# A change to a kernel

A Trainium2 kernel in Tile for eight cores. Each change is traced through the code before it is run; then its result is given, and at the end why.

## The inputs

From the reference program:

~~~python
D_MODEL = 1024
BATCH = 1
SEQ = 2048
DEPTH = 1
MEM_LEN = 256
ATT_WIDTH = D_MODEL // 2
HEAD_DIM = 64
N_ATT_HEADS = ATT_WIDTH // HEAD_DIM
CONV_WIDTH = D_MODEL - ATT_WIDTH
CONV_K = 3
DILATED_PATTERNS = ((128, 1), (512, 4), (2048, 16))
N_MEM_HEADS = 4
MEM_HEAD_DIM = D_MODEL // N_MEM_HEADS
D_FF = 4 * D_MODEL
NORM_EPS = 1e-6
NEG_INF = -1e30
IN_COLS = 3 * ATT_WIDTH + 3 * CONV_WIDTH
kernel_name = "hybrid_dilated_attn_shortconv_block"
_drawn_inputs = setup_float32
def setup_float32(seed: int = 0) -> dict:
    key = jax.random.key(0)
    ks = jax.random.split(key, 17)
    f32 = jnp.float32
    def dense(k, fan_in, shape, gain=1.0):
        return jax.random.normal(k, shape, f32) * (gain * fan_in ** -0.5)
    def gain(k, n):
        return 1.0 + 0.02 * jax.random.normal(k, (n,), f32)
    return {
        "x": jax.random.normal(ks[0], (BATCH, SEQ, D_MODEL), f32),
        "mem": jax.random.normal(ks[1], (BATCH, MEM_LEN, D_MODEL), f32),
        "g_mix": gain(ks[2], D_MODEL),
        "w_in": dense(ks[3], D_MODEL, (D_MODEL, IN_COLS)),
        "conv_w": dense(ks[4], CONV_K, (CONV_K, CONV_WIDTH)),
        "g_attn_out": gain(ks[5], ATT_WIDTH),
        "g_conv_out": gain(ks[6], CONV_WIDTH),
        "w_out": dense(ks[7], D_MODEL, (D_MODEL, D_MODEL), 0.5),
        "g_xattn": gain(ks[8], D_MODEL),
        "g_mem": gain(ks[9], D_MODEL),
        "w_q_mem": dense(ks[10], D_MODEL, (D_MODEL, D_MODEL)),
        "w_kv_mem": dense(ks[11], D_MODEL, (D_MODEL, 2 * D_MODEL)),
        "w_o_mem": dense(ks[12], D_MODEL, (D_MODEL, D_MODEL), 0.5),
        "g_mlp": gain(ks[13], D_MODEL),
        "w_up": dense(ks[14], D_MODEL, (D_MODEL, D_FF)),
        "w_down": dense(ks[15], D_FF, (D_FF, D_MODEL), 0.5),
        "g_final": gain(ks[16], D_MODEL),
    }
def setup_float32(seed=0):
    import zlib
    import numpy as np
    out = dict(_drawn_inputs(seed))
    spreads = {}
    factors = {'g_mix': 3.424,
     'g_attn_out': 8.0,
     'g_conv_out': 8.0,
     'g_xattn': 8.0,
     'g_mem': 8.0,
     'g_mlp': 4.941,
     'g_final': 2.866}
    for name, (base, spread) in spreads.items():
        noise = np.random.default_rng([zlib.crc32(name.encode()), seed]).standard_normal(out[name].shape)
        drawn = base * np.exp(spread * noise) if base else spread * noise
        out[name] = __import__('jax').numpy.asarray(drawn.astype(out[name].dtype))
    for name, factor in factors.items():
        out[name] = (out[name] * factor).astype(out[name].dtype)
    return out
def setup_inputs():
    return {k: jnp.asarray(v).astype(jnp.bfloat16) for k, v in setup_float32(0).items()}
~~~

## The kernel

This version passes the check below.

~~~python
import concourse.bass as bass
from concourse import mybir
from concourse.libnrt import PhysicalAddress
from concourse.replica_groups import get_dma_mask_from_physical, logical_to_physical_core_id
bf = mybir.dt.bfloat16
f32 = mybir.dt.float32
hf = mybir.dt.float16
PRE = 1.0 / 16
LN16 = 2.772588722239781
LN8 = 2.0794415416798357
A = mybir.ActivationFunctionType
Op = mybir.AluOpType
AX = mybir.AxisListType
CORES = ("core_a", "core_b", "hbm")
GROUPS = [list(range(8))]
EPS = 1e-6
NEG = -1e30
BIG = 3e38
KB = 1024
def to_root(tc, cc, sems, dsts, srcs):
    for arm in tc.SwitchCoreId([mybir.EngineType.Pool], n=256):
        rank = arm.logical % 8
        root = arm.logical - rank
        total = 0
        for r in range(8):
            here = logical_to_physical_core_id(root + r, arm.node_id_4)
            there = logical_to_physical_core_id(root, arm.node_id_4)
            mask = get_dma_mask_from_physical(here, there)
            total += bin(mask).count("1")
            if r == rank:
                to = PhysicalAddress.from_phys(there)
                for sem, dst, src in zip(sems, dsts, srcs):
                    cc.remote_dma(dst[:, r, :], src, remote_sem=sem, pid=to.pnc, routing_id=to.rid,
                                  dma_engine_mask=mask)
        if rank == 0:
            for sem, dst in zip(sems, dsts):
                cc.wait_inc(sem, total, acquire=[dst])
def input_shard_spec():
    return {"x": (None, CORES, None), "w_kv_mem": (None, CORES)}
def kernel(tc, ins, outs):
    nc = tc.nc
    V, S, G = nc.vector, nc.scalar, nc.gpsimd
    with (
        tc.sbuf_pool(name="wp", bufs=1) as wp,
        tc.sbuf_pool(name="el", bufs=1) as el,
        tc.sbuf_pool(name="sb", bufs=1) as sb,
        tc.psum_pool(name="mm", bufs=4) as pm,
        tc.psum_pool(name="oo", bufs=2) as pa,
        tc.psum_pool(name="cv", bufs=2) as pc,
        tc.tile_pool(name="dr", bufs=1, space=bass.MemoryType.DRAM) as dr,
    ):
        def mmt(shape=(128, 512), dt=f32):
            return pm.tile(list(shape), dt, name="mm", tag="mm")
        def att(shape=(128, 512), dt=f32):
            return pa.tile(list(shape), dt, name="oo", tag="oo")
        def cvt(shape=(128, 512), dt=f32):
            return pc.tile(list(shape), dt, name="cv", tag="cv")
        def gate(dma, inst):
            tc.add_manual_dep(dma.ins, inst.ins.name,
                              mybir.DependencyInfo(mybir.DependencyClass.Sync, mybir.DependencyReason.DATA),
                              reason="pace")
        class Ordered:
            on = False
            def matmul(self, *a, **k):
                i = nc.tensor.matmul(*a, **k)
                return tc.keep_in_program_order(i) if self.on else i
            def transpose(self, *a, **k):
                i = nc.tensor.transpose(*a, **k)
                return tc.keep_in_program_order(i) if self.on else i
        T = Ordered()
        S.preload_act_table_set("natural_log_exp_and_others")
        xn = [el.tile([128, 1024], bf, name=f"xn{t}", offset=t * 2 * KB) for t in range(2)]
        gmx = sb.tile([8, 128], bf, name="gmx")
        gst = sb.tile([40, 128], bf, name="gst")
        ga = sb.tile([128, 4], bf, name="ga")
        nc.sync.dma_start(out=xn[0][:], in_=ins["x"][0, 0:128, :])
        nc.scalar.dma_start(out=gmx[:], in_=ins["g_mix"].rearrange("(a b) -> a b", b=128))
        nc.scalar.dma_start(out=xn[1][:], in_=ins["x"][0, 128:256, :])
        def load_win(g, deps=(None, None)):
            w = wp.tile([128, 8, 512], bf, name=f"win{g}", offset=g * 8 * KB)
            for h in range(2):
                d = nc.sync.dma_start(out=w[:, h * 4:(h + 1) * 4, :],
                                      in_=ins["w_in"].rearrange("(k p) n -> p k n", p=128)[:, h * 4:(h + 1) * 4, g * 512:(g + 1) * 512])
                if deps[h] is not None:
                    gate(d, deps[h])
            return w
        win = [load_win(0), load_win(1)]
        nc.sync.dma_start(out=gst[0:8, :], in_=ins["g_xattn"].rearrange("(a b) -> a b", b=128))
        nc.sync.dma_start(out=gst[8:16, :], in_=ins["g_mlp"].rearrange("(a b) -> a b", b=128))
        nc.sync.dma_start(out=gst[16:24, :], in_=ins["g_mem"].rearrange("(a b) -> a b", b=128))
        nc.sync.dma_start(out=gst[24:28, :], in_=ins["g_conv_out"].rearrange("(a b) -> a b", b=128))
        nc.sync.dma_start(out=gst[28:40, :], in_=ins["conv_w"].rearrange("t (a b) -> (t a) b", b=128))
        nc.sync.dma_start(out=ga[:], in_=ins["g_attn_out"].rearrange("(m c) -> m c", c=4))
        win.append(load_win(2))
        mn = [el.tile([128, 1024], bf, name=f"mn{t}", offset=(4 + t * 2) * KB) for t in range(2)]
        wkv = wp.tile([128, 8, 256], bf, name="wkv", offset=20 * KB)
        ident = sb.tile([128, 128], bf, name="ident")
        G.memset(ident[:], 0.0)
        G.affine_select(out=ident[:], in_=ident[:], pattern=[[-1, 128]], compare_op=Op.not_equal,
                        fill=1.0, base=0, channel_multiplier=1)
        ones = sb.tile([128, 128], bf, name="ones")
        V.memset(ones[:], 1.0)
        wrm = sb.tile([128, 512], bf, name="wrm")
        V.memset(wrm[:], 0.0)
        epsc = sb.tile([128, 1], f32, name="epsc")
        V.memset(epsc[:], EPS)
        ln16 = sb.tile([128, 3], f32, name="ln16")
        V.memset(ln16[:, 0:1], LN16)
        V.memset(ln16[:, 1:2], LN16 - LN8)
        V.memset(ln16[:, 2:3], 2 * LN16)
        identh = sb.tile([128, 128], hf, name="identh")
        V.tensor_copy(identh[:], ident[:])
        warm = mmt()
        for _ in range(9):
            T.matmul(warm[:], ones[:], wrm[:], start=True, stop=True)
        mb = sb.tile([128, 256], f32, name="mb")
        G.memset(mb[:], 0.0)
        G.affine_select(out=mb[:, 0:128], in_=mb[:, 0:128], pattern=[[1, 128]],
                        compare_op=Op.is_ge, fill=NEG, base=0, channel_multiplier=-1)
        G.affine_select(out=mb[:, 128:256], in_=mb[:, 128:256], pattern=[[-1, 128]],
                        compare_op=Op.is_ge, fill=NEG, base=0, channel_multiplier=1)
        mb3 = sb.tile([128, 4, 128], bf, name="mb3")
        G.memset(mb3[:], 0.0)
        G.affine_select(out=mb3[:], in_=mb3[:], pattern=[[0, 4], [-1, 128]],
                        compare_op=Op.is_ge, fill=NEG, base=0, channel_multiplier=1)
        em = sb.tile([128, 2, 256], bf, name="em")
        G.memset(em[:], BIG)
        G.affine_select(out=em[:, :, 0:128], in_=em[:, :, 0:128], pattern=[[0, 2], [1, 128]],
                        compare_op=Op.is_ge, fill=0.0, base=0, channel_multiplier=-1)
        G.affine_select(out=em[:, :, 128:256], in_=em[:, :, 128:256], pattern=[[0, 2], [-1, 128]],
                        compare_op=Op.is_ge, fill=0.0, base=0, channel_multiplier=1)
        um = sb.tile([128, 4], bf, name="um")
        G.memset(um[:], 1.0)
        G.affine_select(out=um[:], in_=um[:], pattern=[[-32, 4]], compare_op=Op.is_ge, fill=0.0,
                        base=0, channel_multiplier=1)
        G.affine_select(out=um[:], in_=um[:], pattern=[[32, 4]], compare_op=Op.is_ge, fill=0.0,
                        base=31, channel_multiplier=-1)
        bm = sb.tile([128, 32], bf, name="bm")
        with nc.allow_low_precision("exact 0/1 sums"):
            V.tensor_reduce(out=bm[:], in_=ident[:].rearrange("p (u v) -> p v u", u=4), axis=AX.X, op=Op.add)
        hs = sb.tile([8, 128], hf, name="hs")
        G.memset(hs[:], 1.0)
        G.affine_select(out=hs[:], in_=hs[:], pattern=[[1, 128]], compare_op=Op.is_ge, fill=0.0,
                        base=0, channel_multiplier=-16)
        G.affine_select(out=hs[:], in_=hs[:], pattern=[[-1, 128]], compare_op=Op.is_ge, fill=0.0,
                        base=15, channel_multiplier=16)
        hsT = sb.tile([128, 8], bf, name="hsT")
        G.memset(hsT[:], 1.0)
        G.affine_select(out=hsT[:], in_=hsT[:], pattern=[[-16, 8]], compare_op=Op.is_ge, fill=0.0,
                        base=0, channel_multiplier=1)
        G.affine_select(out=hsT[:], in_=hsT[:], pattern=[[16, 8]], compare_op=Op.is_ge, fill=0.0,
                        base=15, channel_multiplier=-1)
        hm = sb.tile([128, 8, 2], f32, name="hm")
        V.memset(hm[:], 1.0)
        V.memset(hm[:, 0:1, :], 0.0)
        qa = wp.tile([128, 2048], hf, name="qa", offset=48 * KB)
        ka = wp.tile([128, 2048], hf, name="ka", offset=52 * KB)
        vT = wp.tile([64, 2048], hf, name="vT", offset=56 * KB)
        osr = wp.tile([65, 2048], hf, name="osr", offset=60 * KB)
        va = wp.tile([128, 3, 16, 65], hf, name="va", offset=112 * KB)
        kvall = wp.tile([128, 8, 2, 256], hf, name="kvall", offset=118 * KB + 256)
        R4 = qa[64:68, :].rearrange("p (n u j) -> p n u j", n=4, u=4)
        dg = sb.tile([128, 4, 128], hf, name="dg")
        V.memset(dg[64:68], 1.0)
        G.affine_select(out=dg[64:68], in_=dg[64:68], pattern=[[1, 4], [0, 128]], compare_op=Op.is_equal,
                        fill=0.0, base=0, channel_multiplier=-1)
        G.memset(qa[64:128, :], 0.0)
        V.memset(ka[64:128, :], 1.0)
        V.memset(va[:, :, :, 64:65], 1.0)
        gT = sb.tile([128, 48], f32, name="gT")
        tg = mmt((128, 1024), bf)
        T.transpose(tg[:, 0:8], gmx[:], ident[0:8, 0:8])
        V.tensor_scalar(gT[:, 0:8], tg[:, 0:8], PRE, None, op0=Op.mult)
        g_mix, g_xat, g_mlp, g_mem, g_cvo = (gT[:, 0:8], gT[:, 8:16], gT[:, 16:24], gT[:, 24:32], gT[:, 32:36])
        cw = gT[:, 36:48].rearrange("p (t c) -> p t c", t=3)
        def gb(g, a, b, n):
            return g[:, a:b].unsqueeze(2).to_broadcast([128, b - a, n])
        def bc(r, n):
            return r.unsqueeze(1).to_broadcast([r.shape[0], n, r.shape[1]])
        def rstd(name, sqt, nch, d, shape=256, pre=False, tag="rst"):
            ps = cvt()
            for k in range(nch):
                T.matmul(ps[:, 0:shape], ones[:], sqt[:, k, :], start=(k == 0), stop=(k == nch - 1))
            r = sb.tile([128, shape], f32, name=name, tag=tag, bufs=2 if tag == "rst" else 1)
            S.activation(r[:], ps[:, 0:shape], A.Ln, bias=epsc[:], scale=1.0 / d)
            if pre == 2:
                rq = sb.tile([128, shape], f32, name=name + "q")
                S.activation(rq[:], r[:], A.Exp, scale=-0.5, bias=ln16[:, 1:2])
                S.activation(r[:], r[:], A.Exp, scale=-0.5, bias=ln16[:, 0:1])
                return r, rq
            if pre:
                S.activation(r[:], r[:], A.Exp, scale=-0.5, bias=ln16[:, 0:1])
            else:
                S.activation(r[:], r[:], A.Exp, scale=-0.5)
            return r
        xg = sb.tile([128, 8, 258], hf, name="xg", tag="t1")
        sq = sb.tile([128, 8, 256], bf, name="sq", tag="t2")
        xT = sb.tile([128, 8, 256], bf, name="xT", tag="t4")
        tps = [cvt((128, 2, 256), bf), att((128, 2, 256), bf), cvt((128, 2, 256), bf), att((128, 2, 256), bf)]
        for j in range(4):
            for kk in range(2):
                for t in range(2):
                    k = 2 * j + kk
                    T.transpose(tps[j][:, kk, t * 128:(t + 1) * 128], xn[t][:, k * 128:(k + 1) * 128], ident[:])
            if j < 2:
                V.tensor_tensor(xg[:, 2 * j:2 * j + 2, 2:258], tps[j][:], gb(g_mix, 2 * j, 2 * j + 2, 256), op=Op.mult)
            else:
                for kk in range(2):
                    k = 2 * j + kk
                    S.activation(xg[:, k, 2:258], tps[j][:, kk, :], A.Copy, scale=g_mix[:, k:k + 1])
        for j in range(4):
            S.activation(sq[:, 2 * j:2 * j + 2, :], tps[j][:], A.Square)
            V.tensor_copy(xT[:, 2 * j:2 * j + 2, :], tps[j][:])
        hx = sb.tile([128, 8, 2], hf, name="hx")
        hall = sb.tile([128, 8, 8, 2], hf, name="hall")
        od = wp.tile([128, 4, 256], hf, name="od", offset=126 * KB + 256)
        dn = sb.tile([8, 256], hf, name="dn")
        col1 = tc.collective(replica_groups=GROUPS, shared_outs=[hall[:], qa[0:64, :], ka[0:64, :], vT[:], kvall[:], od[:], dn[:]], sems=6)
        cc = col1.__enter__()
        q1 = qa[:].rearrange("d (n p) -> d n p", n=16)
        k1 = ka[:].rearrange("d (n p) -> d n p", n=16)
        v1 = vT[:].rearrange("d (n p) -> d n p", n=16)
        q2 = qa[:].rearrange("d (n p r) -> d r n p", n=4, r=4)
        k2 = ka[:].rearrange("d (n p r) -> d r n p", n=4, r=4)
        v2 = vT[:].rearrange("d (n p r) -> d r n p", n=4, r=4)
        q3 = qa[:].rearrange("d (p r) -> d r p", r=16)
        k3 = ka[:].rearrange("d (p r) -> d r p", r=16)
        v3 = vT[:].rearrange("d (p r) -> d r p", r=16)
        emf = em[:].rearrange("p a b -> p (a b)")
        mx3 = sb.tile([128, 16], f32, name="mx3")
        nmx3 = sb.tile([128, 16], hf, name="nmx3")
        def widemax(t):
            ps = att((128, 4, 128))
            T.matmul(ps[:], ident[:], mb3[:], start=True, stop=False)
            for i in range(4):
                r = 4 * t + i
                T.matmul(ps[:, i, :], q3[:, r, :], k3[:, r, :], start=False, stop=(i == 3))
            tc.keep_in_program_order(V.tensor_reduce(out=mx3[:, 4 * t:4 * t + 4], in_=ps[:], axis=AX.X, op=Op.max))
            if t == 3:
                V.tensor_scalar(nmx3[:], mx3[:], -1.0, None, op0=Op.mult)
        T.on = True
        dsts, pace = [qa, ka, vT], {}
        memT = sb.tile([128, 8, 256], hf, name="memT", tag="t5")
        msq = sb.tile([128, 8, 256], bf, name="msq", tag="t2")
        def mem_transposes():
            for j in range(4):
                tp = cvt((128, 2, 256), bf) if j % 2 else att((128, 2, 256), bf)
                for kk in range(2):
                    for t in range(2):
                        k = 2 * j + kk
                        T.transpose(tp[:, kk, t * 128:(t + 1) * 128], mn[t][:, k * 128:(k + 1) * 128], ident[:])
                V.tensor_tensor(memT[:, 2 * j:2 * j + 2, :], tp[:], gb(g_mem, 2 * j, 2 * j + 2, 256), op=Op.mult)
                S.activation(msq[:, 2 * j:2 * j + 2, :], tp[:], A.Square)
        pid = V.partition_id()
        r2e = sb.tile([128, 258], f32, name="r2e")
        V.tensor_copy(r2e[:, 0:2], hm[:, bass.ds(pid, 1), :].rearrange("p o t -> p (o t)"))
        for g in range(3):
            if g == 2:
                for i in range(2):
                    cc.wait_inc(cc.sems[i], inc, acquire=[dsts[i][:]])
                cc.wait_inc(cc.sems[3], inc, acquire=[hall[:]])
            sr = el.tile([128, 4, 256], hf, name=f"src{g}", offset=(8 + g * 2) * KB)
            ps = [mmt((128, 2, 256)) for _ in range(2)]
            for k in range(8):
                wv = win[g][:, k, :].rearrange("p (m c) -> p c m", c=4)
                for c in range(4):
                    pace[g, k] = T.matmul(ps[c // 2][:, c % 2, :], wv[:, c, :], xg[:, k, 2:258],
                             start=(k == 0 and c % 2 == 0), stop=(k == 7 and c % 2 == 1), skip_group_check=True)
                if g == 0 and k == 6:
                    r1, r1q = rstd("r1", sq, 8, 1024, pre=2, tag="r1")
                if g == 2 and k == 2:
                    rm = rstd("rm", msq, 8, 1024)
                if g == 2 and k == 3:
                    V.tensor_tensor(r2e[:, 2:258], r1[:], r1[:], op=Op.mult)
                    tc.keep_in_program_order(V.tensor_copy(
                        xg[:, :, 0:2], hall[:, bass.ds((pid + 7) % 8, 1), :, :].rearrange("p o k t -> p (o k) t")))
                if g == 2 and k > 3:
                    widemax(k - 4)
            for j in range(2):
                V.tensor_tensor(sr[:, 2 * j:2 * j + 2, :], ps[j][:], bc((r1q if g == 0 else r1)[:], 2), op=Op.mult)
            inc = cc.remote_dma_broadcast_einops(
                dsts[g][0:64, :].rearrange("p (r t) -> p r t", r=8), sr[:],
                remote_sem=cc.sems[g], rearrange="R (S j) c t -> S (c j) R t")
            if g == 0:
                tg2 = att((128, 1024), bf)
                T.transpose(tg2[:, 0:40], gst[:], ident[0:40, 0:40])
                V.tensor_copy(gT[:, 8:48], tg2[:, 0:40])
                V.tensor_scalar(gT[:, 8:24], gT[:, 8:24], PRE, None, op0=Op.mult)
                V.tensor_tensor(hx[:], xg[:, :, 256:258], bc(r1[:, 254:256], 8), op=Op.mult)
                cc.remote_dma_broadcast_einops(hall[:], hx[:], remote_sem=cc.sems[3], repeat="R p k t -> S p R k t")
                for t in range(2):
                    gate(nc.sync.dma_start(out=mn[t][:], in_=ins["mem"][0, t * 128:(t + 1) * 128, :]), pace[0, 7])
            if g == 1:
                mem_transposes()
        cc.wait_inc(cc.sems[2], inc, acquire=[vT[:]])
        w_cg = load_win(4, (pace[1, 3], pace[2, 2]))
        w_xc = load_win(5, (pace[2, 2], pace[2, 4]))
        W = {}
        def loads():
            w_bg = load_win(3, (pace["m"], pace["m"]))
            wout = wp.tile([128, 8, 1024], bf, name="wout", offset=64 * KB)
            gate(nc.sync.dma_start(out=wkv[:], in_=ins["w_kv_mem"].rearrange("(k p) n -> p k n", p=128)), pace["m"])
            gate(nc.sync.dma_start(out=wout[:, 4:8, :],
                                   in_=ins["w_out"][512:1024].rearrange("(c p) n -> p c n", p=128)), pace["m"])
            gate(nc.sync.dma_start(out=wout[:, 0:4, :],
                                   in_=ins["w_out"][0:512].rearrange("(m c) n -> m c n", c=4)), pace["m"])
            wqm = wp.tile([128, 8, 1024], bf, name="wqm", offset=80 * KB)
            wom = wp.tile([128, 8, 1024], bf, name="wom", offset=96 * KB)
            for w, nm_ in ((wqm, "w_q_mem"), (wom, "w_o_mem")):
                for h in range(4):
                    gate(nc.sync.dma_start(out=w[:, 2 * h:2 * h + 2, :],
                                           in_=ins[nm_].rearrange("(k p) n -> p k n", p=128)[:, 2 * h:2 * h + 2, :]), pace["m"])
            W.update(bg=w_bg, out=wout, qm=wqm, om=wom)
        idv = identh[:].rearrange("p (n u s) -> p n s u", n=4, s=8)
        o12 = wp.tile([65, 1536], f32, name="o12", offset=0)
        o3s = wp.tile([65, 512], f32, name="o3s", offset=6 * KB)
        def maxpass(n):
            mx = sb.tile([128, 8], f32, name="mx", tag="mx", bufs=2)
            jk = el.tile([128, 256], f32, name="mjk", offset=15 * KB)
            for g in range(4):
                ps = mmt((128, 2, 256))
                los = []
                for i in range(2):
                    if g < 2:
                        b = 4 * n + 2 * g + i
                        q, c, p = q1[:, b, :], k1[:, b, :], k1[:, b - 1:b + 1, :]
                        lone = b == 0
                    else:
                        r = 2 * (g - 2) + i
                        q, c, p = q2[:, r, n, :], k2[:, r, n, :], k2[:, r, n - 1:n + 1, :]
                        lone = n == 0
                    lo = 128 if lone else 0
                    los.append(lo)
                    pace["m"] = T.matmul(ps[:, i, lo:256], q, c if lone else p, start=True, stop=True)
                for i, lo in enumerate(los):
                    V.tensor_tensor_reduce(jk[:, lo:256], ps[:, i, lo:256], mb[:, lo:256], 1.0, NEG, Op.add, Op.max,
                                           mx[:, 2 * g + i:2 * g + i + 1])
                if g < 3:
                    yield
            nmx = sb.tile([128, 8], hf, name="nmx", tag="nmx", bufs=2)
            V.tensor_scalar(nmx[:], mx[:], -1.0, None, op0=Op.mult)
            am = sb.tile([128, 4, 4], hf, name="am", tag="am", bufs=2)
            V.tensor_tensor(am[:], nmx[:, 4:8].unsqueeze(2).to_broadcast([128, 4, 4]),
                            um[:].unsqueeze(1).to_broadcast([128, 4, 4]), op=Op.mult)
            yield
            pt = mmt()
            T.matmul(pt[64:68, 0:128], nmx[:, 0:4], identh[:], start=True, stop=True)
            for r in range(4):
                T.matmul(pt[64:68, 128:256].rearrange("p (v r) -> p r v", r=4)[:, r, :], am[:, r, :], bm[:],
                         start=True, stop=True)
            for e in range(8):
                T.matmul(pt[64:68, 256 + e * 16:256 + (e + 1) * 16], idv[:, n, e, :], nmx3[:], start=True, stop=True)
            nm = sb.tile([128, 128], hf, name="nm", tag="nm", bufs=2)
            V.tensor_reduce(out=nm[64:68, :], in_=pt[64:68, 0:384].rearrange("p (a j) -> p j a", a=3), axis=AX.X, op=Op.min)
            V.tensor_tensor(R4[:, n], dg[64:68], bc(nm[64:68, :], 4), op=Op.mult)
            yield
        def exps(ps, width):
            pT = el.tile([128, 512], bf, name="pT", tag="pT", bufs=8, offset=0)
            S.activation(pT[:, 0:width], ps[:, 0:width], A.Exp)
            return pT
        def masks(pT, w, pool):
            if pool:
                G.affine_select(out=pT[:, 0:w].rearrange("p (a b) -> p a b", b=128)[:, 0::2, :],
                                in_=pT[:, 0:w].rearrange("p (a b) -> p a b", b=128)[:, 0::2, :],
                                pattern=[[0, (w // 128 + 1) // 2], [1, 128]], compare_op=Op.is_ge, fill=0.0, base=0,
                                channel_multiplier=-1)
                G.affine_select(out=pT[:, 0:w].rearrange("p (a b) -> p a b", b=128)[:, 1::2, :],
                                in_=pT[:, 0:w].rearrange("p (a b) -> p a b", b=128)[:, 1::2, :],
                                pattern=[[0, w // 256], [-1, 128]], compare_op=Op.is_ge, fill=0.0, base=0,
                                channel_multiplier=1)
            else:
                V.tensor_tensor(pT[:, 0:w], pT[:, 0:w], emf[:, 0:w], op=Op.min)
        def triangle(pT, pool):
            v = pT[:].rearrange("p (a b) -> p a b", a=4)
            if pool:
                G.affine_select(out=v, in_=v, pattern=[[0, 4], [1, 128]], compare_op=Op.is_ge, fill=0.0, base=0,
                                channel_multiplier=-1)
            else:
                V.tensor_tensor(v, v, em[:, 0:1, 0:128].to_broadcast([128, 4, 128]), op=Op.min)
        pending = []
        def flush(keep):
            while len(pending) > keep:
                pending.pop(0)()
        def span(n):
            st = {}
            def pv(dst, lhsT, rhs, last=False):
                if not st:
                    st["o"] = att()
                T.matmul(dst(st["o"]), lhsT, rhs, start="first" not in st, stop=last, skip_group_check=True)
                st["first"] = 1
            b0 = 4 * n
            def at(lo, w):
                return lambda o: o[0:65, lo:lo + w]
            def at2(r):
                return lambda o: o[0:65, :].rearrange("d (p r) -> d r p", r=4)[:, r, :]
            psA = mmt()
            for i in range(2):
                T.matmul(psA[:, i * 256:(i + 1) * 256], k1[:, b0 + i, :], q1[:, b0 + i:b0 + i + 2, :], start=True, stop=True)
            pA = exps(psA, 512)
            masks(pA, 512, True)
            def pvA():
                for i in range(2):
                    pv(at(i * 128, 256), va[:, 0, b0 + i, :], pA[:, i * 256:(i + 1) * 256])
            pending.append(pvA)
            yield
            psB = mmt()
            T.matmul(psB[:, 0:256], k1[:, b0 + 2, :], q1[:, b0 + 2:b0 + 4, :], start=True, stop=True)
            T.matmul(psB[:, 256:384], k1[:, b0 + 3, :], q1[:, b0 + 3, :], start=True, stop=True)
            wB = 384
            if n:
                wB = 512
                T.matmul(psB[:, 384:512], k1[:, b0 - 1, :], q1[:, b0, :], start=True, stop=True)
            pB = exps(psB, wB)
            masks(pB, wB, False)
            def pvB():
                pv(at(256, 256), va[:, 0, b0 + 2, :], pB[:, 0:256])
                pv(at(384, 128), va[:, 0, b0 + 3, :], pB[:, 256:384])
                if n:
                    pv(at(0, 128), va[:, 0, b0 - 1, :], pB[:, 384:512])
            pending.append(pvB)
            yield
            def done():
                if n < 3:
                    S.activation(o12[:, n * 512:(n + 1) * 512], st["o"][0:65, :], A.Copy)
                else:
                    V.tensor_tensor(osr[:, 1536:2048], st["o"][0:65, :], o3s[:], op=Op.add)
            if n == 0:
                ps = mmt()
                for r in range(4):
                    T.matmul(ps[:, r * 128:(r + 1) * 128], k2[:, r, 0, :], q2[:, r, 0, :], start=True, stop=True)
                pT = exps(ps, 512)
                triangle(pT, True)
                def pvC():
                    for r in range(4):
                        pv(at2(r), va[:, 1, r, :], pT[:, r * 128:(r + 1) * 128], last=(r == 3))
                    done()
                pending.append(pvC)
                yield
            else:
                for h in range(2):
                    ps = mmt()
                    for i in range(2):
                        r = 2 * h + i
                        T.matmul(ps[:, i * 256:i * 256 + 128], k2[:, r, n, :], q2[:, r, n, :], start=True, stop=True)
                        T.matmul(ps[:, i * 256 + 128:i * 256 + 256], k2[:, r, n - 1, :], q2[:, r, n, :], start=True, stop=True)
                    pT = exps(ps, 512)
                    masks(pT, 512, h == 0)
                    def pvC(h=h, pT=pT):
                        for i in range(2):
                            r = 2 * h + i
                            pv(at2(r), va[:, 1, 4 * n + r, :], pT[:, i * 256:i * 256 + 128])
                            pv(at2(r), va[:, 1, 4 * n - 4 + r, :], pT[:, i * 256 + 128:i * 256 + 256], last=(r == 3))
                        if h == 1:
                            done()
                    pending.append(pvC)
                    yield
        def wide(t):
            ps = mmt()
            for i in range(4):
                r = 4 * t + i
                T.matmul(ps[:, i * 128:(i + 1) * 128], k3[:, r, :], q3[:, r, :], start=True, stop=True)
            pT = exps(ps, 512)
            triangle(pT, t % 2 == 1)
            def pvW():
                o3 = att((128, 4, 128))
                for i in range(4):
                    T.matmul(o3[0:65, i, :], va[:, 2, 4 * t + i, :], pT[:, i * 128:(i + 1) * 128], start=True, stop=True)
                S.activation(o3s[:].rearrange("d (p r) -> d r p", r=16)[:, 4 * t:4 * t + 4, :], o3[0:65, :, 96:128], A.Copy)
                V.tensor_tensor(osr[:].rearrange("d (p r) -> d r p", r=16)[:, 4 * t:4 * t + 4, 0:96], o3[0:65, :, 0:96],
                                o12[:].rearrange("d (p r) -> d r p", r=16)[:, 4 * t:4 * t + 4, 0:96], op=Op.add)
            pending.append(pvW)
        merged = sb.tile([128, 8, 256], hf, name="merged", tag="t3")
        cnv = el.tile([128, 4, 256], f32, name="cnv", offset=16 * KB)
        cgs = wp.tile([128, 4, 258], f32, name="cgs", offset=8 * KB)
        u = wp.tile([128, 4, 258], hf, name="u", offset=13 * KB)
        dgw = wp.tile([128, 4, 3, 128], bf, name="dgw", offset=16 * KB)
        for c in range(4):
            for tap in range(3):
                tc.keep_in_program_order(G.tensor_scalar(dgw[:, c, tap, :], ident[:], cw[:, tap, c:c + 1], None, op0=Op.mult))
        csq = sb.tile([128, 8, 256], bf, name="csq", tag="t2")
        def conv():
            for c in range(4):
                pcg = cvt()
                for k in range(8):
                    T.matmul(pcg[:, 0:258], w_cg[:, k, c * 128:(c + 1) * 128], xg[:, k, :], start=(k == 0), stop=(k == 7))
                    yield
                S.activation(cgs[:, c, :], pcg[:, 0:258], A.Copy)
            for c in range(4):
                pxc = cvt()
                for k in range(8):
                    T.matmul(pxc[:, 0:258], w_xc[:, k, c * 128:(c + 1) * 128], xg[:, k, :], start=(k == 0), stop=(k == 7))
                    yield
                V.tensor_tensor(cgs[:, c, :], pxc[:, 0:258], cgs[:, c, :], op=Op.mult)
                G.tensor_tensor(u[:, c, :], cgs[:, c, :], r2e[:], op=Op.mult)
            for c in range(4):
                pbg = cvt()
                for k in range(8):
                    T.matmul(pbg[:, 0:256], W["bg"][:, k, c * 128:(c + 1) * 128], xg[:, k, 2:258], start=(k == 0), stop=(k == 7))
                    yield
                for tap in range(3):
                    T.matmul(pbg[:, 256:512], dgw[:, c, tap, :], u[:, c, tap:tap + 256], start=(tap == 0), stop=(tap == 2))
                yield
                bgs = sb.tile([128, 256], f32, name="bgs", tag="ct", bufs=1)
                S.activation(bgs[:], pbg[:, 0:256], A.Copy)
                V.tensor_tensor(cnv[:, c, :], pbg[:, 256:512], bgs[:], op=Op.mult)
                (V if c == 3 else G).tensor_tensor(cnv[:, c, :], cnv[:, c, :], r1[:], op=Op.mult)
                S.activation(csq[:, c, :], cnv[:, c, :], A.Square)
        cgen = conv()
        def fill(x):
            for _ in range(x):
                next(cgen, None)
        def vparts():
            for p, vv in enumerate((v1, v2, v3)):
                tp = att((128, 16, 64), hf)
                for b in range(16):
                    src = vv[:, b, :] if p != 1 else vv[:, b % 4, b // 4, :]
                    T.transpose(tp[:, b, :], src, identh[0:64, 0:64])
                S.activation(va[:, p, :, 0:64], tp[:], A.Copy)
                yield
        vgen = vparts()
        M = [maxpass(n) for n in range(4)]
        for g in range(4):
            next(M[0])
            fill(5)
            if g == 1:
                loads()
        next(vgen)
        for g in range(4):
            next(M[1])
            if g == 1:
                next(M[0])
            else:
                next(vgen, None)
            fill(5)
        ws = list(range(4))
        for n in range(4):
            sp = span(n)
            for g in range(4):
                next(sp, None)
                flush(2)
                if n < 2:
                    next(M[n + 2])
                if (n == 2 and g == 3) or (n == 3 and g < 3):
                    wide(ws.pop(0))
                if n < 3 and g == 1:
                    next(M[n + 1])
                fill(4)
        flush(0)
        for _ in cgen:
            pass
        rc = rstd("rc", csq, 4, 512)
        for c in range(4):
            V.scalar_tensor_tensor(merged[:, 4 + c, :], cnv[:, c, :], g_cvo[:, c:c + 1], rc[:],
                                   op0=Op.mult, op1=Op.mult)
        i1 = cc.remote_dma_broadcast_einops(dn[:], osr[64:65, :], remote_sem=cc.sems[5],
                                            rearrange="R o (S t) -> S (R o) t")
        i2 = cc.remote_dma_broadcast_einops(od[:], osr[0:64, :], remote_sem=cc.sems[5],
                                            rearrange="R (c j) (S t) -> S (R j) c t", sizes=dict(c=4))
        cc.wait_inc(cc.sems[5], i1 + i2, acquire=[od[:], dn[:]])
        pkv = cvt((128, 2, 256))
        for a in range(2):
            for k in range(8):
                T.matmul(pkv[:, a, :], wkv[:, k, a * 128:(a + 1) * 128], memT[:, k, :], start=(k == 0), stop=(k == 7))
        kvs = sb.tile([128, 2, 256], hf, name="kvs")
        V.tensor_tensor(kvs[:], pkv[:], bc(rm[:], 2), op=Op.mult)
        inc = cc.remote_dma_broadcast_einops(kvall[:], kvs[:], remote_sem=cc.sems[4], repeat="R p a m -> S p R a m")
        cc.wait_inc(cc.sems[4], inc, acquire=[kvall[:]])
        col1.__exit__(None, None, None)
        pw = [mmt((128, 2, 256)) for _ in range(4)]
        def wout_conv(o):
            for c in range(4, 8):
                T.matmul(pw[o // 2][:, o % 2, :], W["out"][:, c, o * 128:(o + 1) * 128], merged[:, c, :],
                         start=(c == 4 and o % 2 == 0), stop=False, skip_group_check=True)
        odq = sb.tile([128, 8, 256], bf, name="odq", tag="t2")
        rdl = sb.tile([8, 256], f32, name="rdl")
        rds = sb.tile([8, 256], f32, name="rds")
        rdh = sb.tile([8, 256], hf, name="rdh")
        S.activation(rdl[:], dn[:], A.Ln)
        S.activation(odq[:, 0:2, :], od[:, 0:2, :], A.Square)
        V.tensor_tensor(odq[:, 2:4, :], od[:, 2:4, :], od[:, 2:4, :], op=Op.mult)
        S.activation(rds[:], rdl[:], A.Exp, scale=-2.0)
        S.activation(rdh[:], rdl[:], A.Exp, scale=-1.0)
        psh = cvt()
        for c in range(4):
            T.matmul(psh[0:8, 0:256], hsT[:], odq[:, c, :], start=(c == 0), stop=(c == 3))
        T.matmul(psh[:, 256:512], hs[:], rdh[:], start=True, stop=True)
        at_ = el.tile([128, 4, 256], hf, name="at_", offset=10 * KB)
        ssh = sb.tile([8, 256], bf, name="ssh")
        V.tensor_tensor(ssh[:], psh[0:8, 0:256], rds[:], op=Op.mult)
        for j in range(2):
            fin = V.tensor_tensor(at_[:, 2 * j:2 * j + 2, :], od[:, 2 * j:2 * j + 2, :], bc(psh[:, 256:512], 2), op=Op.mult)
        gaf = sb.tile([128, 4], f32, name="gaf")
        tc.keep_in_program_order(V.tensor_copy(gaf[:], ga[:]))
        wup = []
        for g in range(8):
            w = wp.tile([128, 8, 512], bf, name=f"wup{g}", offset=g * 8 * KB)
            for h in range(2):
                d = nc.sync.dma_start(out=w[:, 4 * h:4 * h + 4, :],
                                  in_=ins["w_up"].rearrange("(k p) n -> p k n", p=128)[:, 4 * h:4 * h + 4, g * 512:(g + 1) * 512])
                gate(d, fin)
            wup.append(w)
        wdn = []
        for g in range(8):
            w = wp.tile([128, 4, 1024], bf, name=f"wdn{g}", offset=(64 + g * 8) * KB)
            for h in range(2):
                nc.sync.dma_start(out=w[:, 2 * h:2 * h + 2, :],
                                  in_=ins["w_down"].rearrange("(k p) n -> p k n", p=128)[:, 4 * g + 2 * h:4 * g + 2 * h + 2, :])
            wdn.append(w)
        gfb = sb.tile([128, 1024], bf, name="gfb")
        nc.sync.dma_start(out=gfb[:], in_=ins["g_final"][:].partition_broadcast(128))
        for o in range(3):
            wout_conv(o)
        pra = cvt()
        T.matmul(pra[:, 0:256], ones[0:8, :], ssh[:], start=True, stop=True)
        ra = sb.tile([128, 256], f32, name="ra")
        S.activation(ra[:], pra[:, 0:256], A.Ln, bias=epsc[:], scale=1.0 / 512)
        S.activation(ra[:], ra[:], A.Exp, scale=-0.5)
        for o in range(3, 8):
            wout_conv(o)
        for c in range(4):
            V.scalar_tensor_tensor(merged[:, c, :], at_[:, c, :], gaf[:, c:c + 1], ra[:], op0=Op.mult, op1=Op.mult)
        xr = sb.tile([128, 8, 256], f32, name="xr")
        x2g = sb.tile([128, 8, 258], hf, name="x2g", tag="t1")
        sq2 = sb.tile([128, 8, 256], bf, name="sq2", tag="t2")
        for c in range(2):
            for o in range(8):
                T.matmul(pw[o // 2][:, o % 2, :], W["out"][:, c, o * 128:(o + 1) * 128], merged[:, c, :],
                         start=False, stop=False, skip_group_check=True)
        for b in range(4):
            for o in (2 * b, 2 * b + 1):
                for c in (2, 3):
                    T.matmul(pw[b][:, o % 2, :], W["out"][:, c, o * 128:(o + 1) * 128], merged[:, c, :],
                             start=False, stop=(c == 3 and o % 2 == 1), skip_group_check=True)
            V.tensor_tensor(xr[:, 2 * b:2 * b + 2, :], pw[b][:], xT[:, 2 * b:2 * b + 2, :], op=Op.add)
            for o in (2 * b, 2 * b + 1):
                if o % 2:
                    V.tensor_scalar(x2g[:, o, 0:256], xr[:, o, :], g_xat[:, o:o + 1], None, op0=Op.mult)
                else:
                    S.activation(x2g[:, o, 0:256], xr[:, o, :], A.Copy, scale=g_xat[:, o:o + 1])
            S.activation(sq2[:, 2 * b:2 * b + 2, :], xr[:, 2 * b:2 * b + 2, :], A.Square)
        r2 = rstd("r2", sq2, 8, 1024, pre=1)
        T.on = False
        vm = el.tile([128, 2, 4, 2, 128], hf, name="vm", offset=16 * KB)
        for mc in range(2):
            tp = cvt((128, 8, 128), hf)
            for h in range(4):
                for a in range(2):
                    T.transpose(tp[:, 2 * h + a, :], kvall[:, 4 + h, a, mc * 128:(mc + 1) * 128], identh[:])
            S.activation(vm[:, mc].rearrange("p h a d -> p (h a) d"), tp[:], A.Copy)
        qm = sb.tile([128, 8, 256], hf, name="qm", tag="t5")
        omT = sb.tile([128, 8, 256], hf, name="omT", tag="t3")
        for h in range(4):
            ps = mmt((128, 2, 256))
            for a in range(2):
                o = 2 * h + a
                for k in range(8):
                    T.matmul(ps[:, a, :], W["qm"][:, k, o * 128:(o + 1) * 128], x2g[:, k, 0:256], start=(k == 0), stop=(k == 7))
            V.tensor_tensor(qm[:, 2 * h:2 * h + 2, :], ps[:], bc(r2[:], 2), op=Op.mult)
            pss = att((128, 2, 256))
            for t in range(2):
                for a in range(2):
                    T.matmul(pss[:, t, :], qm[:, 2 * h + a, t * 128:(t + 1) * 128], kvall[:, h, a, :], start=(a == 0), stop=(a == 1))
            mxm = sb.tile([128, 2], f32, name="mxm", tag="mxm", bufs=2)
            V.tensor_reduce(out=mxm[:], in_=pss[:], axis=AX.X, op=Op.max)
            V.tensor_scalar(mxm[:], mxm[:], -1.0 / 16, None, op0=Op.mult)
            P = el.tile([128, 2, 256], hf, name="P", tag="P", bufs=2, offset=12 * KB)
            sm = sb.tile([128, 2], f32, name="sm", tag="sm", bufs=2)
            for t in range(2):
                S.activation(P[:, t, :], pss[:, t, :], A.Exp, bias=mxm[:, t:t + 1], scale=1.0 / 16, accum_out=sm[:, t:t + 1])
            V.reciprocal(sm[:], sm[:])
            tpm = cvt((128, 2, 256), hf)
            for t in range(2):
                V.tensor_scalar(P[:, t, :], P[:, t, :], sm[:, t:t + 1], None, op0=Op.mult)
                for mc in range(2):
                    T.transpose(tpm[:, mc, t * 128:(t + 1) * 128], P[:, t, mc * 128:(mc + 1) * 128], identh[:])
            pTm = el.tile([128, 2, 256], hf, name="pTm", tag="pTm", bufs=2, offset=14 * KB)
            S.activation(pTm[:], tpm[:], A.Copy)
            po = cvt((128, 2, 256))
            for a in range(2):
                for mc in range(2):
                    T.matmul(po[:, a, :], vm[:, mc, h, a, :], pTm[:, mc, :], start=(mc == 0), stop=(mc == 1))
            S.activation(omT[:, 2 * h:2 * h + 2, :], po[:], A.Copy)
        pw = [mmt((128, 2, 256)) for _ in range(4)]
        for c in range(6):
            for o in range(8):
                T.matmul(pw[o // 2][:, o % 2, :], W["om"][:, c, o * 128:(o + 1) * 128], omT[:, c, :],
                         start=(c == 0 and o % 2 == 0), stop=False, skip_group_check=True)
        x3g = sb.tile([128, 8, 258], hf, name="x3g", tag="t1")
        x3b = sb.tile([128, 8, 256], bf, name="x3b", tag="t4")
        for b in range(4):
            for o in (2 * b, 2 * b + 1):
                for c in (6, 7):
                    T.matmul(pw[b][:, o % 2, :], W["om"][:, c, o * 128:(o + 1) * 128], omT[:, c, :], start=False, stop=(c == 7 and o % 2 == 1), skip_group_check=True)
            V.tensor_tensor(xr[:, 2 * b:2 * b + 2, :], pw[b][:], xr[:, 2 * b:2 * b + 2, :], op=Op.add)
            for o in (2 * b, 2 * b + 1):
                if o % 2:
                    V.tensor_scalar(x3g[:, o, 0:256], xr[:, o, :], g_mlp[:, o:o + 1], None, op0=Op.mult)
                else:
                    S.activation(x3g[:, o, 0:256], xr[:, o, :], A.Copy, scale=g_mlp[:, o:o + 1])
            S.activation(x3b[:, 2 * b:2 * b + 2, :], xr[:, 2 * b:2 * b + 2, :], A.Copy)
        aT = el.tile([128, 32, 256], bf, name="aT", offset=0)
        for i in range(16):
            ps = mmt((128, 2, 256))
            for a in range(2):
                o = 2 * i + a
                for k in range(8):
                    T.matmul(ps[:, a, :], wup[o // 4][:, k, (o % 4) * 128:(o % 4 + 1) * 128], x3g[:, k, 0:256],
                             start=(k == 0), stop=(k == 7))
            rl = el.tile([128, 2, 256], f32, name="rl", tag="rl", bufs=2, offset=16 * KB)
            S.activation(rl[:], ps[:], A.Relu)
            V.tensor_tensor(aT[:, 2 * i:2 * i + 2, :], ps[:], rl[:], op=Op.mult)
        x3n, r3q = [], []
        x3nt = sb.tile([128, 2, 1024], bf, name="x3nt", tag="t3")
        obt = sb.tile([128, 2, 1024], bf, name="obt", tag="t5")
        for t in range(2):
            tp = cvt((128, 1024), bf)
            for k in range(8):
                T.transpose(tp[:, k * 128:(k + 1) * 128], x3b[:, k, t * 128:(t + 1) * 128], ident[:])
            xx = x3nt[:, t, :]
            S.activation(xx, tp[:], A.Copy)
            s3 = sb.tile([128, 1], f32, name=f"s3{t}")
            jk = sb.tile([128, 1024], bf, name="jk", tag="t2")
            S.activation(jk[:], xx, A.Square, accum_out=s3[:])
            S.activation(s3[:], s3[:], A.Ln, bias=epsc[:], scale=1.0 / 1024)
            S.activation(s3[:], s3[:], A.Exp, scale=-1.0, bias=ln16[:, 2:3])
            x3n.append(xx)
            r3q.append(s3)
        og = outs[0][0].rearrange("(r t p) f -> t p r f", r=8, t=2)
        gall = wp.tile([128, 2, 8 * 1024], bf, name="gall", offset=0)
        parts = [gall[:, 0], gall[:, 1]]
        G.memset(gall[:, 0], 0.0)
        G.memset(gall[:, 1], 0.0)
        col3 = tc.collective(replica_groups=GROUPS, shared_outs=[gall[:]], sems=5)
        cc = col3.__enter__()
        for t in range(2):
            py = [mmt() for _ in range(2)]
            x4 = sb.tile([128, 1024], f32, name="x4", tag="t1", bufs=1)
            s4 = sb.tile([128, 2], f32, name="s4", tag="s4", bufs=2)
            for h in range(2):
                for k in range(32):
                    T.matmul(py[h][:], aT[:, k, t * 128:(t + 1) * 128], wdn[k // 4][:, k % 4, h * 512:(h + 1) * 512],
                             start=(k == 0), stop=(k == 31))
                V.scalar_tensor_tensor(x4[:, h * 512:(h + 1) * 512], py[h][:], r3q[t][:], x3n[t][:, h * 512:(h + 1) * 512],
                                       op0=Op.mult, op1=Op.add)
                jk = sb.tile([128, 1024], bf, name="jk", tag="t2")
                S.activation(jk[:, 0:512], x4[:, h * 512:(h + 1) * 512], A.Square, accum_out=s4[:, h:h + 1])
                if h == 0:
                    rb = sb.tile([128, 1], f32, name="rb", tag="rb", bufs=2)
                    V.tensor_scalar(rb[:], s4[:, 0:1], 1.0 / 1024, EPS, op0=Op.mult, op1=Op.add)
            rf = sb.tile([128, 1], f32, name="rf", tag="rf", bufs=2)
            S.activation(rf[:], s4[:, 1:2], A.Ln, bias=rb[:], scale=1.0 / 1024)
            S.activation(rf[:], rf[:], A.Exp, scale=-0.5)
            n = 4 if t else 1
            w = 1024 // n
            for p in range(n):
                V.scalar_tensor_tensor(obt[:, t, p * w:(p + 1) * w], x4[:, p * w:(p + 1) * w], rf[:],
                                       gfb[:, p * w:(p + 1) * w], op0=Op.mult, op1=Op.mult)
            parts[t] = [parts[t][:, p * 1024 * 8 // n:(p + 1) * 1024 * 8 // n].rearrange("q (r f) -> q r f", r=8) for p in range(n)]
            to_root(tc, cc, cc.sems[t:t + n], parts[t], [obt[:, t, p * w:(p + 1) * w] for p in range(n)])
            for p in range(n):
                nc.sync.dma_start(out=og[t][:, :, p * w:(p + 1) * w], in_=parts[t][p])
        col3.__exit__(None, None, None)
~~~

## The check

Each version is built for the chip and then run in the instruction-level simulator with its race detector on. The run must end, and the outputs must be finite and agree with the reference within bounds. A version can fail by a data race, a semaphore race, a deadlock, NaN or inf, wrong values, a read of memory that it has not written, or a refusal by the build. The simulator fills memory that was never written with NaN and refuses most reads of bytes that still belong to an earlier tile. Tile gives a tile its slot at its first write; tiles of one tag take their slots in the order in which the code first writes them, while other ready work may be reordered; a deadlock over slots is found when the kernel is built. The race detector takes semaphore waits and drains, with what follows from them, as order. Queue order serves between TensorE's matmuls and transposes, except in the row-tile case below; on another engine it does not order a compute instruction's write after an earlier compute instruction's read, whatever the distance. It also counts as data races, when nothing orders them, two engines on one PSUM bank and 32-partition quadrant, reads included; two matmuls from different row tiles of one tiling mode into one bank and quadrant; and two Pool instructions in which different Q7 cores both read or both write the same 16 partitions, the cores being counted from each operand's start partition. A wait on an engine's compute instruction covers its earlier compute instructions. Most reads of SBUF or PSUM bytes last written under another tensor's name are refused, padding included.

## Change 1, to the kernel above

~~~diff
--- before.py
+++ after.py
@@ -285,6 +285,8 @@
                 tg2 = att((128, 1024), bf)
                 T.transpose(tg2[:, 0:40], gst[:], ident[0:40, 0:40])
                 V.tensor_copy(gT[:, 8:48], tg2[:, 0:40])
+                gaf = sb.tile([128, 4], f32, name="gaf")
+                V.tensor_copy(gaf[:], ga[:])
                 V.tensor_scalar(gT[:, 8:24], gT[:, 8:24], PRE, None, op0=Op.mult)
                 V.tensor_tensor(hx[:], xg[:, :, 256:258], bc(r1[:, 254:256], 8), op=Op.mult)
                 cc.remote_dma_broadcast_einops(hall[:], hx[:], remote_sem=cc.sems[3], repeat="R p k t -> S p R k t")
@@ -462,7 +464,7 @@
             pT = exps(ps, 512)
             triangle(pT, t % 2 == 1)
             def pvW():
-                o3 = att((128, 4, 128))
+                o3 = mmt((128, 4, 128))
                 for i in range(4):
                     T.matmul(o3[0:65, i, :], va[:, 2, 4 * t + i, :], pT[:, i * 128:(i + 1) * 128], start=True, stop=True)
                 S.activation(o3s[:].rearrange("d (p r) -> d r p", r=16)[:, 4 * t:4 * t + 4, :], o3[0:65, :, 96:128], A.Copy)
@@ -540,7 +542,7 @@
                 flush(2)
                 if n < 2:
                     next(M[n + 2])
-                if (n == 2 and g == 3) or (n == 3 and g < 3):
+                if (n == 2 and g > 1) or (n == 3 and g < 2):
                     wide(ws.pop(0))
                 if n < 3 and g == 1:
                     next(M[n + 1])
@@ -562,10 +564,6 @@
             for k in range(8):
                 T.matmul(pkv[:, a, :], wkv[:, k, a * 128:(a + 1) * 128], memT[:, k, :], start=(k == 0), stop=(k == 7))
         kvs = sb.tile([128, 2, 256], hf, name="kvs")
-        V.tensor_tensor(kvs[:], pkv[:], bc(rm[:], 2), op=Op.mult)
-        inc = cc.remote_dma_broadcast_einops(kvall[:], kvs[:], remote_sem=cc.sems[4], repeat="R p a m -> S p R a m")
-        cc.wait_inc(cc.sems[4], inc, acquire=[kvall[:]])
-        col1.__exit__(None, None, None)
         pw = [mmt((128, 2, 256)) for _ in range(4)]
         def wout_conv(o):
             for c in range(4, 8):
@@ -576,8 +574,8 @@
         rds = sb.tile([8, 256], f32, name="rds")
         rdh = sb.tile([8, 256], hf, name="rdh")
         S.activation(rdl[:], dn[:], A.Ln)
-        S.activation(odq[:, 0:2, :], od[:, 0:2, :], A.Square)
-        V.tensor_tensor(odq[:, 2:4, :], od[:, 2:4, :], od[:, 2:4, :], op=Op.mult)
+        for j in range(2):
+            V.tensor_tensor(odq[:, 2 * j:2 * j + 2, :], od[:, 2 * j:2 * j + 2, :], od[:, 2 * j:2 * j + 2, :], op=Op.mult)
         S.activation(rds[:], rdl[:], A.Exp, scale=-2.0)
         S.activation(rdh[:], rdl[:], A.Exp, scale=-1.0)
         psh = cvt()
@@ -587,10 +585,8 @@
         at_ = el.tile([128, 4, 256], hf, name="at_", offset=10 * KB)
         ssh = sb.tile([8, 256], bf, name="ssh")
         V.tensor_tensor(ssh[:], psh[0:8, 0:256], rds[:], op=Op.mult)
-        for j in range(2):
-            fin = V.tensor_tensor(at_[:, 2 * j:2 * j + 2, :], od[:, 2 * j:2 * j + 2, :], bc(psh[:, 256:512], 2), op=Op.mult)
-        gaf = sb.tile([128, 4], f32, name="gaf")
-        tc.keep_in_program_order(V.tensor_copy(gaf[:], ga[:]))
+        for c in range(4):
+            fin = V.scalar_tensor_tensor(at_[:, c, :], od[:, c, :], gaf[:, c:c + 1], psh[:, 256:512], op0=Op.mult, op1=Op.mult)
         wup = []
         for g in range(8):
             w = wp.tile([128, 8, 512], bf, name=f"wup{g}", offset=g * 8 * KB)
@@ -608,17 +604,21 @@
             wdn.append(w)
         gfb = sb.tile([128, 1024], bf, name="gfb")
         nc.sync.dma_start(out=gfb[:], in_=ins["g_final"][:].partition_broadcast(128))
-        for o in range(3):
-            wout_conv(o)
+        wout_conv(0)
         pra = cvt()
         T.matmul(pra[:, 0:256], ones[0:8, :], ssh[:], start=True, stop=True)
         ra = sb.tile([128, 256], f32, name="ra")
+        rah = sb.tile([128, 256], hf, name="rah")
         S.activation(ra[:], pra[:, 0:256], A.Ln, bias=epsc[:], scale=1.0 / 512)
-        S.activation(ra[:], ra[:], A.Exp, scale=-0.5)
-        for o in range(3, 8):
+        S.activation(rah[:], ra[:], A.Exp, scale=-0.5)
+        for o in range(1, 8):
             wout_conv(o)
-        for c in range(4):
-            V.scalar_tensor_tensor(merged[:, c, :], at_[:, c, :], gaf[:, c:c + 1], ra[:], op0=Op.mult, op1=Op.mult)
+        for j in range(2):
+            V.tensor_tensor(merged[:, 2 * j:2 * j + 2, :], at_[:, 2 * j:2 * j + 2, :], bc(rah[:], 2), op=Op.mult)
+        V.tensor_tensor(kvs[:], pkv[:], bc(rm[:], 2), op=Op.mult)
+        inc = cc.remote_dma_broadcast_einops(kvall[:], kvs[:], remote_sem=cc.sems[4], repeat="R p a m -> S p R a m")
+        cc.wait_inc(cc.sems[4], inc, acquire=[kvall[:]])
+        col1.__exit__(None, None, None)
         xr = sb.tile([128, 8, 256], f32, name="xr")
         x2g = sb.tile([128, 8, 258], hf, name="x2g", tag="t1")
         sq2 = sb.tile([128, 8, 256], bf, name="sq2", tag="t2")
~~~

### Trace

**Step 1. The hunks in order.**
- Hunk 1: `gaf` is allocated and copied from `ga` inside the `g == 0` branch, on VectorE.
- Hunk 2: `o3` in `pvW` moves from tag `oo` (2 slots) to tag `mm` (4 slots).
- Hunk 3: the `wide` calls move from (n,g) = (2,3),(3,0),(3,1),(3,2) to (2,2),(2,3),(3,0),(3,1).
- Hunk 4: the kvs product, the `kvall` broadcast on `cc.sems[4]`, its wait and the exit of `col1` leave their place.
- Hunk 5: both halves of the `odq` square are taken on VectorE.
- Hunk 6: `at_` is formed per c with `gaf` as pointer scalar and PSUM `psh` as in1; the old `gaf` lines go.
- Hunk 7: `wout_conv` is split 1 and 7, `rah` (fp16) replaces the second `ra` write, `merged[:, 0:4]` becomes two products, and the lines of hunk 4 reappear here.

**Step 2. `gaf`.** `ga` is filled by `nc.sync.dma_start(out=ga[:], ...)` at the head of the kernel, [128,4] bf16. The copy converts to f32 in an SBUF tile with a tag of its own. The only reader is now the `at_` loop, which is later. Nothing else writes either tile, so this access is ordered by the data dependency on the load.

**Step 3. `o3` in tag `mm`: shape and slots.** [128,4,128] f32 is 2 KiB per partition, one bank, like the other `mm` tiles. Could a slot be held for ever? Between the `ps` of `wide` and its `o3`, the code writes score tiles of later steps. Each of those is released by one Exp, which needs a `pT` slot (8) and no later PSUM tile. `o3` itself is released by the ScalarE copy and the VectorE add, whose other operands are `o3s`, `osr` and `o12`. The slot question therefore moves to whether `o12` is ready, which belongs to the next step.

**Step 4. The moved `wide` calls.** The lines that matter inside `pvW` are `V.tensor_tensor(osr...[:, 4 * t:4 * t + 4, 0:96], o3[0:65, :, 0:96], o12[:].rearrange("d (p r) -> d r p", r=16)[:, 4 * t:4 * t + 4, 0:96], op=Op.add)`. With column = 16p + r and p from 0 to 95, t = 0 reads columns from 0 up to 16·95 + 3 = 1523, so all three 512-column thirds of `o12` are touched.

The thirds are written by `done()`: `S.activation(o12[:, n * 512:(n + 1) * 512], ...)`, for n = 0, 1, 2. For n > 0, `done()` runs in `pvC` only `if h == 1`. Is the closure for (n=2, h=1) emitted before the first `pvW`?

The queue is a list with `pending.pop(0)`, so emission follows the order of appending. In each turn the order is `next(sp)`, `flush(2)`, then `wide`.

First trip, n = 0: g=0 appends pvA, g=1 pvB, g=2 pvC, which holds `done()` for the first third; at g=3 the generator is finished. No `wide` is called. n = 1: pvA, pvB, pvC0, pvC1, still no `wide`. The second third is emitted when pvC1 of n=1 is popped, at n=2, g=1.

n = 2:
- g=0: pvA appended; flush leaves [pvC1 of n=1, pvA].
- g=1: pvB appended; flush pops pvC1 of n=1 and leaves [pvA, pvB].
- g=2: pvC0 appended; flush leaves [pvB, pvC0]; the condition `n == 2 and g > 1` holds, so `wide(0)` appends pvW0: [pvB, pvC0, pvW0].
- g=3: pvC1 appended: [pvB, pvC0, pvW0, pvC1]; flush pops pvB and pvC0; `wide(1)` appends pvW1: [pvW0, pvC1, pvW1].

n = 3, g=0: pvA appended, four entries; flush(2) pops pvW0 first and pvC1 second.

So pvW0 is emitted before the `done()` of n=2. Under the old condition the first `wide` came at (2,3), after pvC1 had been appended, so pvC1 was popped first.

**Step 5. What that read finds.** For pvW0, p from 64 to 95 falls in columns 1024 to 1523 of `o12`. Does anything else write those bytes under the name `o12`? The only writes to `o12` are the three activations in `done()`, and there is no memset. Could the scheduler place the write first? The read precedes the write in the code, so the tracked dependency is write after read: `done()` of n=2 waits for the pvW0 add, not the reverse.

`o12` sits at `offset=0` of `wp`, 6 KiB long, over the bytes of `win0` (offset 0, 8 KiB). Columns 1024 to 1535 are bytes 4096 to 6143, last written by the `win0` load. The read is therefore of bytes never written as `o12`, still holding another tile's data. It is met on every schedule. Later closures pvW1 to pvW3 come after pvC1 and are sound; t = 0 alone is at fault.

**Step 6. PSUM slots in tag `cv`.** `pkv` stays alive until the moved kvs product. `psh` takes the other slot and `pra` needs a third write. `psh` is released after `ssh` and the four `at_` products, none of which needs `pra`. The kvs product needs only `pkv` and `rm`, so it can also run early on VectorE as ready work. No cycle appears.

**Step 7. The late exit of `col1`.** `wup` loads (0 to 64 KiB) now precede the `kvall` broadcast in the code. They cover `qa`, `ka`, `vT` and `osr`. `wdn6` and `wdn7` overlap `kvall` (118.25 to 126.25 KiB). `kvall` is named in `shared_outs` when `col1` is entered, and its later readers hold off `wdn`. Whether entering claims its slot, and how a remote send's source read is tracked, stands in lines not printed; no finding rests on it. `at_` (10 to 12 KiB) overlies `src1`, but `od` arriving from all cores follows from their having waited for `ka`, so those sends had landed.

**Step 8. Arithmetic of hunks 5 to 7.** `scalar_tensor_tensor` has one PSUM input (`psh`) and an SBUF pointer scalar, legal by the Trainium skill's PSUM page, which allows one tensor input from PSUM per VectorE instruction. The order of factors, `od`·`gaf`·1/dn and then `rah`, matches the old product. `ssh` uses `odq` and `rds` only, so the norm is unchanged. fp16 `rah` is a rounding of an rstd, a small change. `rah` is written by the Exp before the two products read it.

**Step 9. Weighing.** The read in step 5 is certain and comes in the attention phase, ahead of everything in hunks 4 to 7. The forecast is a refusal when pvW0 reads columns 1024 to 1523 of `o12`, which hold `win0` data and not yet the result of span 2. An undecided slot order for `kvall` is a weaker, later possibility.

Verdict before the run: it reads memory that it has not written, or goes out of bounds (chance of passing: 3 in 100).

### Result

The version read memory that it had not written, or went out of bounds.

~~~text
concourse.bass_interp.WorkerFailure: Worker process crashed during simulation: 1 (exit code 1), 2 (exit code 1), 3 (exit code 1), 4 (exit code 1), 5 (exit code 1), 6 (exit code 1), 7 (exit code 1), 8 (exit code 1)
Worker 1 raised RuntimeError: Attempt to read data for sbuf tensor o12_489 (id: 60) accessed memory that's potentially conflicting with
- win0_123 (line 80, id: 11)
(The other workers' errors are in this exception's `raised`, and on stderr.)
~~~

## Trying a fix

Steps 4 and 5 found this fault: the message's `o12_489` over `win0_123` is pvW0's add reading the third of `o12` still unwritten, because `wide(0)` at (2,2) queues it before pvC1. The repair must emit pvC1 first; swapping the two queue entries keeps the earlier `wide` calls.

~~~diff
--- before.py
+++ after.py
@@ -540,4 +540,6 @@
             for g in range(4):
                 next(sp, None)
+                if n == 2 and g == 3:
+                    pending.append(pending.pop(-2))
                 flush(2)
                 if n < 2:
~~~

At (2,3) the queue becomes [pvB, pvC0, pvC1, pvW0], so at (3,0) `done()` fills the last third of `o12` before pvW0 reads it. The other wide closures still precede pvC1 of n=3, which reads `o3s`. At most four closures wait against eight `pT` slots, and the `mm` tiles show no cycle. The remaining risk is a second fault from the late exit of `col1`, with `at_` and the `wup` loads now ahead of it. Chance of passing: 76 in 100.

The patched version passed the check.

The run confirms that with pvC1 queued ahead of pvW0 the whole version passes, the late exit of `col1` included; the patched version was not run on a chip. The patch cures the fault: it reorders two closures and keeps all four `wide` calls at their new places. It gives up only the earlier place of pvW0 before pvC1. Hunks 4 to 7 were tested only together.

## Why change 1 failed

The deciding rule is code order: a read emitted first makes the later write wait for it, so no schedule could have put the third of `o12` in place. This comes from the code; the refusal comes from the message. The kernel before the change was protected by its first `wide` call at (2,3), after pvC1 had been appended.

A chip would be harmed: by the code, `win0`'s bf16 bytes would be added as f32 into 4·32 = 128 columns of `osr` (not run).

The trace in hindsight. Step 4 decided it, by running the `pending` list, and step 5 named the stale tile, `win0`, which the message confirms. Step 8 slips on a point the forecast does not rest on: the factors are the same, but neither their order nor their rounding is. The old code formed `od`·1/dn, rounded it to fp16 as `at_` and only then multiplied by `gaf`. Recounted: 16·95 + 3 = 1523, bytes 4096 to 6143, and `kvall` at 118.25 to 126.25 KiB all hold. Since the build reached simulation, it found no slot deadlock, which settles the slot questions of steps 3 and 6. Step 7 rested in part on lines not printed; the patched version keeps the late broadcast and exit and passed the check with them, though how Tile claims the slot of `kvall` is still not shown.

To carry over. When a call that appends to a deferred queue is moved earlier, list the queue turn by turn and check, for each closure that reads a shared tile, that every closure writing a slice it reads is popped before it.
